# A change to a kernel

A Trainium2 kernel in Tile. Each change is traced through the code before it is run; then its result is given, and at the end why.

## The inputs

From the reference program:

~~~python
D_MODEL = 2048
BATCH = 1
SEQ = 256
DEPTH = 1
CHUNK = 64
N_META = 16
META_PAD = (-N_META) % CHUNK
D_HG = D_MODEL // 2
HG_HEADS = 8
HG_DK = D_HG // HG_HEADS
D_S5 = D_MODEL - D_HG
S5_GROUP = 16
S5_GROUPS = D_S5 // S5_GROUP
S5_STATE = 64
D_IN = 4 * D_HG + D_S5
D_FF = 5632
CONV_W = 3
EPS = 1e-6
F_FLOOR = 1e-6
DT_MIN = 1e-3
DT_MAX = 1e-1
kernel_name = "hymba_hgrn2_s5_convffn_block"
_first_inputs = setup_inputs
_narrow_inputs = setup_inputs
~~~

The reference program's inputs, by name, type and shape:

~~~text
x: float32 [1, 256, 2048]
meta_tokens: float32 [16, 2048]
lb_logits: float32 [1, 1024]
norm_mix: float32 [1, 2048]
w_in: float32 [1, 2048, 5120]
hg_norm: float32 [1, 1024]
s5_lambda_re: float32 [1, 64, 64]
s5_lambda_im: float32 [1, 64, 64]
s5_log_step: float32 [1, 64]
s5_b_re: float32 [1, 64, 64, 16]
s5_b_im: float32 [1, 64, 64, 16]
s5_c_re: float32 [1, 64, 16, 64]
s5_c_im: float32 [1, 64, 16, 64]
s5_d: float32 [1, 1024]
w_glu: float32 [1, 1024, 1024]
b_glu: float32 [1, 1024]
s5_norm: float32 [1, 1024]
w_out: float32 [1, 2048, 2048]
norm_ffn: float32 [1, 2048]
w_ffn_gate: float32 [1, 2048, 5632]
w_ffn_up: float32 [1, 2048, 5632]
ffn_conv_w: float32 [1, 3, 5632]
ffn_conv_b: float32 [1, 5632]
w_ffn_down: float32 [1, 5632, 2048]
final_norm: float32 [2048]
~~~

## The kernel

This version passes the check below. Parts that the changes do not touch are left out, as marked.

~~~python
from contextlib import ExitStack
import numpy as np
import concourse.bass as bass
import concourse.tile as tile
from concourse import mybir
from concourse._compat import with_exitstack
F32 = mybir.dt.float32
F32R = mybir.dt.float32r
I32 = mybir.dt.int32
AF = mybir.ActivationFunctionType
ALU = mybir.AluOpType
PSUM = bass.MemoryType.PSUM
SEQ = 256
NM = 16
T = SEQ + NM
D = 2048
KD = D // 128
DH = 1024
NH = 8
NG = 64
NP = NG // 2
S5P = 64
S5H = 16
FF = 5632
KF = FF // 128
T0 = NM - 2
NPH = 4
TH = T // NPH
K0 = T0 // NPH
NK = TH - K0
NQ = T - T0
NS = NPH * NK
QS = NS - NQ
EPS = 1e-6
FLOOR = 1e-6
ORDER = "u0 h0 u1 h1 u2 h2 u3 h3 g0 g1 g2 g3"
U0 = 16
NWARM = 8
NWARM2 = 10
LATE = 1.003
LEV = [1, 2, 4, 8, 16, 32, 64]
MAGIC = 12582912.0
LOG2E = 1.4426950408889634
LN2_HI = 0.693359375
LN2_LO = -2.12194440e-4
TWO_PI = 6.283185307179586
PI2_A = 6.28125
PI2_B = 1.9350051879882812e-3
PI2_C = TWO_PI - PI2_A - PI2_B
def constants():
    ident = np.eye(128, dtype=np.float32)
    masks = np.zeros((128, len(LEV), 64), np.float32)
    s = np.arange(128)
    for l, h in enumerate(LEV):
        t = np.array([b * 2 * h + h + j for b in range(128 // (2 * h)) for j in range(h)])
        masks[:, l, :] = (s[:, None] // (2 * h) == t[None, :] // (2 * h)) & (s[:, None] % (2 * h) < h)
    misc = np.zeros((128, 34), np.float32)
    misc[:, 7] = 1.0
    misc[:, 15] = (s // S5H) % 2 == 0
    misc[:, 16] = (s // S5H) % 2 == 1
    misc[:, 17] = (s != NM - 1)
    misc[:, 18:26] = (s[:, None] % 32 == np.arange(NH)) & (s[:, None] < 64)
    misc[:, 26:34] = s[:, None] // S5H == np.arange(8)
    return ident, masks.reshape(128, -1), misc
@with_exitstack
def hymba_kernel(ctx: ExitStack, tc: tile.TileContext, x, meta, lb_logits, norm_mix, w_in, hg_norm,
# ... lines 67 to 69 left out
    nc = tc.nc
    act, dve, pool, pe, sp = nc.scalar, nc.vector, nc.gpsimd, nc.tensor, nc.sync
    def fact(dst, src, func=AF.Identity, **kw):
        act.activation(out=dst, in_=src, func=func, **kw)
    def tt(dst, a, b, op, eng=dve):
        eng.tensor_tensor(out=dst, in0=a, in1=b, op=op)
    def ts(dst, a, s1, op0, s2=None, op1=None, eng=dve):
        if op1 is None:
            eng.tensor_scalar(out=dst, in0=a, scalar1=s1, scalar2=None, op0=op0)
        else:
            eng.tensor_scalar(out=dst, in0=a, scalar1=s1, scalar2=s2, op0=op0, op1=op1)
    def stt(dst, a, s, b, op0, op1, **kw):
        dve.scalar_tensor_tensor(out=dst, in0=a, scalar=s, in1=b, op0=op0, op1=op1, **kw)
    class pri:
        def __init__(self, off):
            self.off = int(off * 100000)
        def __enter__(self):
            tc.cur_priority += self.off
        def __exit__(self, *a):
            tc.cur_priority -= self.off
    MUL, ADD, SUB, MAX, MIN = ALU.mult, ALU.add, ALU.subtract, ALU.max, ALU.min
    const = ctx.enter_context(tc.tile_pool(name="const", bufs=1))
    xnp = ctx.enter_context(tc.tile_pool(name="xn", bufs=1))
    wrp = ctx.enter_context(tc.tile_pool(name="wr", bufs=3))
    wsp = ctx.enter_context(tc.tile_pool(name="ws", bufs=3))
    resp = ctx.enter_context(tc.tile_pool(name="res", bufs=1))
    ident = const.tile([128, 128], F32, name="ident")
    masks = const.tile([128, len(LEV), 64], F32, name="masks")
    misc = const.tile([128, 34], F32, name="misc")
    ones = const.tile([128, 128], F32, name="ones")
    onehot = misc[:, 0:15]
    def rsqrt(p, src, shape, scale, nm, eps=EPS, tags=None):
        tg = tags or (nm + "v", nm + "y", nm + "t")
        v = p.tile(shape, F32, tag=tg[0], name=nm + "v")
        y = p.tile(shape, F32, tag=tg[1], name=nm + "y")
        t = p.tile(shape, F32, tag=tg[2], name=nm + "t")
        ts(v, src, scale, MUL, eps, ADD)
        ts(t.bitcast(I32), v.bitcast(I32), 1, ALU.logical_shift_right)
        ts(y.bitcast(I32), t.bitcast(I32), -1, MUL, 0x5F3759DF, ADD)
        for _ in range(3):
            tt(t, y, y, MUL)
            stt(t, v, -0.5, t, MUL, MUL)
            stt(y, t, 1.5, y, ADD, MUL)
        return y
    def wload(src, parts=1):
        raw = wrp.tile([128, 2, 1024], F32, tag="raw", name="raw")
        if parts == 2:
            for a in range(2):
                sp.dma_start(out=raw[:, a].rearrange("p (a n) -> p a n", n=src.shape[2]), in_=src[:, 4 * a:4 * a + 4])
            return raw
        sp.dma_start(out=raw.rearrange("p a n -> p (a n)").rearrange("p (a n) -> p a n", n=src.shape[2]), in_=src)
        return raw
    early = []
    deps = []
    def wunit(src):
        with pri(-4):
            return wsplit(early.pop(0), (dve, pool), 2, deps.pop(0)) if early else wsplit(wload(src))
    def wsplit(raw, eng=(dve, dve), parts=1, dep=None):
        res = []
        n = 1024 // parts
        for hf in range(2):
            hi = wsp.tile([128, 1024], F32R, tag="whi", name="whi")
            lo = wsp.tile([128, 1024], F32R, tag="wlo", name="wlo")
            if dep is not None and dep[hf] is not None:
                act.copy(out=hi[:, 0:1], in_=dep[hf])
            for i in range(parts):
                c = slice(i * n, (i + 1) * n)
                act.copy(out=hi[:, c], in_=raw[:, hf, c])
                tt(lo[:, c], raw[:, hf, c], hi[:, c].bitcast(F32), SUB, eng[max(hf, i)])
            res.append((hi, lo))
        return res
    def colunit(w, k, c):
        return w[k * 1024:(k + 1) * 1024, c * 256:(c + 1) * 256].rearrange("(a p) n -> p a n", p=128)
    wpri = [1]
    def mm3(accs, units, rhs, n0, n1):
        last = len(units) - 1
        for ui, (u, k0) in enumerate(units):
            for hf, (hi, lo) in enumerate(u):
                for m in range(2):
                    for k in range(4):
                        kt = k0 + hf * 4 + k
                        lh = hi[:, k * 256 + m * 128:k * 256 + m * 128 + 128]
                        ll = lo[:, k * 256 + m * 128:k * 256 + m * 128 + 128]
                        first = ui == 0 and hf == 0 and k == 0
                        end = ui == last and hf == 1 and k == 3
                        xh, xl = rhs(kt)
                        with pri(wpri[0]):
                            pe.matmul(accs[m], lh, xh[:, n0:n1], start=first, stop=False)
                            pe.matmul(accs[m], lh, xl[:, n0:n1], start=False, stop=False)
                            pe.matmul(accs[m], ll, xh[:, n0:n1], start=False, stop=end)
    xh = xnp.tile([128, KD, T], F32R, tag="xh", name="xh")
    xl = xnp.tile([128, KD, T], F32R, tag="xl", name="xl")
    vcol = const.tile([128, 100], F32, name="vcol")
    ccol = const.tile([128, 132], F32, name="ccol")
    V_LB, V_HG, V_D, V_BG, V_S5, V_FFN, V_CB = 0, 8, 16, 24, 32, 40, 56
    lbc = const.tile([128, 2, NH], F32, name="lbc")
    pmms = ExitStack()
    pmm = pmms.enter_context(tc.tile_pool(name="pmm", bufs=3, space=PSUM))
    pa = ExitStack()
    pbu = pa.enter_context(tc.tile_pool(name="pbu", bufs=1, space=PSUM))
    py = pa.enter_context(tc.tile_pool(name="py", bufs=1, space=PSUM))
    psc = pa.enter_context(tc.tile_pool(name="psc", bufs=1, space=PSUM))
    ptp = pa.enter_context(tc.tile_pool(name="ptp", bufs=1, space=PSUM))
    s5s_ = ExitStack()
    s5p = s5s_.enter_context(tc.tile_pool(name="s5", bufs=1))
    ogp = s5s_.enter_context(tc.tile_pool(name="og", bufs=1))
    prs = ExitStack()
    prm = prs.enter_context(tc.tile_pool(name="prm", bufs=1))
    xs = ExitStack()
    xin = xs.enter_context(tc.tile_pool(name="xin", bufs=1))
    tc.cur_priority -= 900000
    xt = [xin.tile([128, D], F32, name=f"x{b}") for b in range(2)]
    xm = xin.tile([NM, D], F32, name="xm")
    sca = ogp.tile([128, NH * NQ], F32, tag="gs", name="sca")
    scb = ogp.tile([128, NH * NQ], F32, tag="oT", name="scb")
    nrow = scb[0:KD, 256:384]
    xT = resp.tile([128, KD, T], F32, name="xT")
    hT = xT[:, :, T0:T]
    tc.cur_priority -= 900000
    sp.dma_start(out=ident, in_=c_ident)
    sp.dma_start(out=xm, in_=meta)
    HD = D // 2
    vrow = scb[0:100, 0:128]
    srow = scb[0:96, 128:256]
    lrow = prm.tile([96, 2], F32, name="lrow")
    crow = prm.tile([66, 2, 128], F32, name="crow")
# ... lines 196 to 210 left out
    sp.dma_start(out=misc, in_=c_misc)
    sp.dma_start(out=masks, in_=c_masks.rearrange("p (l n) -> p l n", n=64))
    early.append(wload(colunit(w_in, 1, U0)))
    junk = xin.tile([128, D], mybir.dt.bfloat16, name="junk")
    junk2 = xin.tile([128, D], mybir.dt.bfloat16, name="junk2")
    epst = const.tile([128, 1], F32, name="epst")
    dve.memset(epst, EPS)
    def sqrt_rs(src, n, nm, p=prm):
        v, r, y, t = (p.tile([128, 1], F32, name=nm + c) for c in "vryt")
        fact(r[:n], src, AF.Sqrt, scale=1.0 / D, bias=epst[:n])
        ts(v[:n], src, 1.0 / D, MUL, EPS, ADD)
        dve.reciprocal(out=y[:n], in_=r[:n])
        stt(t[:n], y[:n], v[:n], y[:n], MUL, MUL)
        stt(y[:n], t[:n], -3.0, y[:n], ADD, MUL)
        return y[:n]
    def row_rs(a, n, parts, nm):
        ss = prm.tile([128, 2 * parts], F32, name=nm + "ss")
        tot = prm.tile([128, 1], F32, name=nm + "st")
        w = D // (2 * parts)
        for i in range(parts):
            c0, c1 = slice(2 * i * w, (2 * i + 1) * w), slice((2 * i + 1) * w, (2 * i + 2) * w)
            fact(junk[:n, c0], a[:, c0], AF.Square, accum_out=ss[:n, 2 * i:2 * i + 1])
            stt(junk2[:n, c1], a[:, c1], 1.0, a[:, c1], MUL, MUL, accum_out=ss[:n, 2 * i + 1:2 * i + 2])
        dve.tensor_reduce(out=tot[:n], in_=ss[:n], axis=mybir.AxisListType.X, op=ADD)
        return sqrt_rs(tot[:n], n, nm)
    warm = prm.tile([1, 1], F32, name="warm")
    dve.memset(warm, 1.0)
    fact(warm, warm, AF.Sqrt)
    wps = pmm.tile([128, 128], F32, tag="mm", name="wps")
    for _ in range(NWARM):
        pe.matmul(wps, ident, ident, start=True, stop=True)
    rbp = [pmm.tile([128, NM + 128], F32, tag="mm", name=f"rbp{b}") for b in range(2)]
    rbs = xin.tile([128, T], F32, name="rbs")
    def spread(r, n, ps):
        pe.matmul(ps, r.to_broadcast([n, 128]), ident[0:n, 0:n], start=True, stop=True)
    rm = row_rs(xm, NM, 1, "rm")
    rb = [None, None]
    for b in range(2):
        rb[b] = row_rs(xt[b], 128, 2, f"rb{b}")
        if b == 0:
            spread(rm, NM, rbp[0][:, 0:NM])
            spread(rb[0], 128, rbp[0][:, NM:])
            act.copy(out=rbs[:, 0:NM + 128], in_=rbp[0])
        else:
            spread(rb[1], 128, rbp[1][:, 0:128])
# ... lines 256 to 258 left out
        for i in range(4):
            pp, tg = ((pbu, "bu"), (py, "y"), (psc, "sc"), (pbu, "bu"))[i]
            xps = pp.tile([128, 4, 128], F32, tag=tg, name="xps")
# ... lines 262 to 268 left out
        if b == 0:
            xps = ptp.tile([128, KD, NM], F32, tag="tp", name="xps")
# ... lines 271 to 273 left out
            gm = prm.tile([128, KD], F32, name="gm")
            gps = ptp.tile([128, KD], F32, tag="tp", name="gps")
# ... lines 276 to 280 left out
    for kt in range(KD):
        xn = xin.tile([128, T], F32, tag="xn", name="xn", bufs=4)
        stt(xn, xT[:, kt], gm[:, kt:kt + 1], rbs, MUL, MUL)
        act.copy(out=xh[:, kt, :], in_=xn)
# ... lines 285 to 287 left out
    vps = ptp.tile([128, 100], F32, tag="tp", name="vps")
# ... lines 289 to 292 left out
    def st(nm, p=prm, tag=None):
        return p.tile([128, NP], F32, tag=tag or nm, name=nm)
    dve.tensor_copy(out=srow[64:96].rearrange("p (g q) -> p g q", g=2),
                    in_=lrow[64:96].unsqueeze(2).to_broadcast([32, 2, S5P]))
    sps = ptp.tile([128, 96], F32, tag="tp", name="sps")
# ... lines 298 to 336 left out
    pw = s5p.tile([128, 9, 2, NP], F32, name="pw")
# ... lines 338 to 357 left out
    dve.reciprocal(out=den, in_=den)
# ... lines 359 to 367 left out
    le = prm.tile([128, NH], F32, name="le")
    lg = vcol[:, V_LB:V_LB + NH]
    tt(lz, lg, lg, SUB)
    lq = prm.tile([128, NH], F32, name="lq")
    fact(lq, lz, AF.Sigmoid, scale=-1.0)
    fact(le, lz, AF.Sigmoid)
    dve.reciprocal(out=lq, in_=lq)
    tt(le, le, lq, MUL)
    dve.reciprocal(out=lz, in_=le)
# ... lines 377 to 380 left out
    def square(d_, a_):
        stt(pt, pw[:, a_, 1], -2.0, pw[:, a_, 1], MUL, MUL)
        stt(pw[:, d_, 1], pw[:, a_, 0], 2.0, pw[:, a_, 1], MUL, MUL)
        ts(pw[:, d_, 0], pt, 1.0, ADD)
    for a_ in range(6):
        square(a_ + 1, a_)
    p2 = [prm.tile([128, 2, NP], F32, name=f"p2{i}") for i in range(2)]
# ... lines 388 to 392 left out
    a2 = s5p.tile([128, 2, NP], F32, name="a2")
    tt(a2, pw[:, 1], r2.unsqueeze(1).to_broadcast([128, 2, NP]), MUL)
    ew = s5p.tile([128, NP, 3, 17], F32, name="ew")
# ... lines 396 to 400 left out
    cpc = s5p.tile([128, NP, NPH, 2, S5H], F32, name="cpc")
    for ri, c in enumerate((c_re, c_im)):
        sp.dma_start(out=craw[:, ri], in_=c.rearrange("o (b g) h p -> (o g h) b p", b=8))
        act.copy(out=cx[ri], in_=craw[:, ri].unsqueeze(2).to_broadcast([128, 8, 2, S5P]))
    for hb in range(2):
        for ri in range(2):
            tp = ptp.tile([128, 4, 128], F32, tag="tp", name="ctp")
            with pri(LATE):
              for b in range(4):
                pe.transpose(tp[:, b], cx[ri][:, hb * 4 + b].rearrange("p a b -> p (a b)"), ident)
            for g in range(2):
                pr = slice(64 * g, 64 * g + 64)
# ... lines 413 to 416 left out
    for lv, n in ((2, 1), (3, 2), (4, 4), (5, 8)):
        cb = pw[:, lv, 0].unsqueeze(2).unsqueeze(3).to_broadcast([128, NP, 2, n])
        sb = pw[:, lv, 1].unsqueeze(2).unsqueeze(3).to_broadcast([128, NP, 2, n])
        tt(et2[:, :, :, 0:n], ew[:, :, 1:3, 0:n], cb, MUL)
        tt(et3[:, :, :, 0:n], ew[:, :, 0:2, 0:n], sb, MUL)
        tt(ew[:, :, 1:3, n:2 * n], et2[:, :, :, 0:n], et3[:, :, :, 0:n], ADD)
        fact(ew[:, :, 0, n:2 * n], ew[:, :, 2, n:2 * n], AF.Copy, scale=-1.0)
    act.copy(out=ew[:, :, 1:3, 16:17].rearrange("p j s b -> p s (j b)"), in_=pw[:, 6])
    fact(ew[:, :, 0, 16:17].rearrange("p j b -> p (j b)"), pw[:, 6, 1], AF.Copy, scale=-1.0)
    def c_kinds(hb):
        hs_ = slice(16 * hb, 16 * hb + 16)
        cv = cpc[:, hs_]
        for d_, s_, n, (ar, ai) in ((0, 3, 1, (zr, zi)), (1, 0, 1, (abr, xi)), (2, 0, 2, (a2[:, 0], a2[:, 1]))):
            t_ = [sca[:, 1024 * i:1024 * i + 512 * n].rearrange("p (j k r h) -> p j k r h", k=n, r=2, h=S5H)
                  for i in range(2)]
            for z, w in zip(t_, (ar, ai)):
                tt(z.rearrange("p j k r h -> p j (k r h)"), cv[:, :, s_:s_ + n].rearrange("p j k r h -> p j (k r h)"),
                   w[:, hs_].unsqueeze(2).to_broadcast([128, 16, 32 * n]), MUL)
            tt(cv[:, :, d_:d_ + n, 0], t_[0][:, :, :, 0], t_[1][:, :, :, 1], ADD)
            tt(cv[:, :, d_:d_ + n, 1], t_[0][:, :, :, 1], t_[1][:, :, :, 0], SUB)
    c_kinds(0)
    cpt = [s5p.tile([128, 4, NPH, 2, 2, S5H], F32, name=f"cp{i}") for i in range(2)]
    r4t = [s5p.tile([128, 2, 4, TH], F32, name=f"r4t{i}") for i in range(1)]
    for z_ in r4t + cpt:
        pool.memset(z_, 0.0)
    cps = ptp.tile([128, 132], F32, tag="tp", name="cps")
    with pri(LATE):
        for a in range(2):
            pe.transpose(cps[:, 66 * a:66 * (a + 1)], crow[:, a], ident[0:66, 0:66])
    act.copy(out=ccol, in_=cps)
    hgs = ExitStack()
    hgp = hgs.enter_context(tc.tile_pool(name="hg", bufs=1))
    s5ws = ExitStack()
    s5w = s5ws.enter_context(tc.tile_pool(name="s5w", bufs=2))
    ysb = s5p.tile([128, 8, NPH, TH], F32, name="ysb")
    def s5_b(j):
        js = slice(4 * j, 4 * j + 4)
        bp = s5w.tile([128, NPH, 2, 4, S5H], F32, tag="bp", name="bp", bufs=1)
        for ri, b in enumerate((b_re, b_im)):
            sp.dma_start(out=bp[:, 3, ri], in_=b[0, j * 8:(j + 1) * 8].rearrange("(j g) p h -> (g p) j h", g=2))
        for n, ar, ai in ((1, abr[:, js], xi[:, js]), (2, a2[:, 0, js], a2[:, 1, js])):
            src, dst = bp[:, 4 - n:4], bp[:, 4 - 2 * n:4 - n]
            t1 = s5w.tile([128, 2, 2, 4, S5H], F32, tag="bt1", name="bt1", bufs=1)
            t2 = s5w.tile([128, 2, 2, 4, S5H], F32, tag="bt2", name="bt2", bufs=1)
            for t, a in ((t1, ar), (t2, ai)):
                tt(t[:, 0:n].rearrange("p s r j h -> p (s r) j h"), src.rearrange("p s r j h -> p (s r) j h"),
                   a.unsqueeze(1).unsqueeze(3).to_broadcast([128, 2 * n, 4, S5H]), MUL, pool)
            f = lambda z, r: z[:, 0:n, r].rearrange("p s j h -> p s (j h)")
            tt(f(dst, 0), f(t1, 0), f(t2, 1), SUB, pool)
            tt(f(dst, 1), f(t1, 1), f(t2, 0), ADD, pool)
        cp = cpt[j % 2]
        for g in range(2):
            pr = slice(64 * g, 64 * g + 64)
            act.copy(out=cp[pr, :, :, :, g, :].rearrange("p j k r h -> p (j k r) h"),
                     in_=cpc[pr, js].rearrange("p j k r h -> p (j k r) h"))
        bt = s5w.tile([128, 4, 128], F32, tag="bt", name="bt", bufs=1)
        bq = s5w.tile([128, 2, 2, 2, S5H, NPH], F32, tag="bq", name="bq", bufs=1)
        for k in range(2):
            act.copy(out=bq[:, k].rearrange("p r i h s -> p (r i) h s"),
                     in_=bp[:, :, :, k:4:2].rearrange("p s r i h -> p (r i) h s"))
        tp = ptp.tile([128, 4, 128], F32, tag="tp", name="btp")
        for k in range(4):
            pe.transpose(tp[:, k], bq[:, k % 2, k // 2].rearrange("p i h s -> p (i h s)"), ident)
        act.copy(out=bt, in_=tp)
        ktp = ptp.tile([128, 3, S5H], F32, tag="tp", name="ktp")
        for ri in range(2):
            for q in range(4):
                pe.matmul(ktp[32 * q:32 * q + 32], cp[:, q, 0, ri].rearrange("p g h -> p (g h)"),
                          bp[:, 1:4, ri, q], start=(ri == 0), stop=(ri == 1), skip_group_check=True)
        kz = s5w.tile([128, 3, 128], F32, tag="kz", name="kz", bufs=1)
        kw = s5w.tile([128, 3, 8, S5H], F32, tag="bq", name="kw", bufs=1)
        tt(kw, ktp.unsqueeze(2).to_broadcast([128, 3, 8, S5H]),
           misc[:, 26:34].unsqueeze(1).unsqueeze(3).to_broadcast([128, 3, 8, S5H]), MUL)
        tp = ptp.tile([128, 3, 128], F32, tag="tp", name="kwp")
        for k in range(3):
            pe.transpose(tp[:, k], kw[:, k].rearrange("p g h -> p (g h)"), ident)
        act.copy(out=kz, in_=tp)
        return bt, kz, cp
    def s5_u(j, ps):
        pv = ps.rearrange("p (k s) -> p s k", s=NPH)
        act.copy(out=ysb[:, j], in_=pv)
    def s5_split(j):
        R = s5w.tile([128, 2, 2, TH], F32, tag="R", name="R")
        for q in range(4):
            h = 64 * (q // 2)
            for g in range(2):
                c = 32 * q + 16 * g
                sp.dma_start(out=R[h:h + 64, q % 2, g], in_=ysb[c:c + 16, j])
        return (R,)
    def s5_rot(j):
        W = s5w.tile([128, 3, 4, TH], F32, tag="W", name="W", bufs=1)
        P = s5w.tile([128, 2, 2, 4 * TH], F32, tag="P", name="P", bufs=1)
        js = slice(4 * j, 4 * j + 4)
        act.copy(out=W[:, :, :, 0:17], in_=ew[:, js].rearrange("p j c b -> p c j b"))
        for lv, n in ((7, 17), (8, 34)):
            c, sn = (pw[:, lv, i, js].unsqueeze(1).unsqueeze(3).to_broadcast([128, 2, 4, n]) for i in range(2))
            tmp, tmq = (P[:, i].rearrange("p b (j n) -> p b j n", j=4) for i in range(2))
            tt(tmp[:, :, :, 0:n], W[:, 0:2, :, 0:n], sn, MUL)
            tt(tmq[:, :, :, 0:n], W[:, 1:3, :, 0:n], c, MUL)
            tt(W[:, 1:3, :, n:2 * n], tmq[:, :, :, 0:n], tmp[:, :, :, 0:n], ADD)
            fact(W[:, 0, :, n:2 * n], W[:, 2, :, n:2 * n], AF.Copy, scale=-1.0)
        act.copy(out=r4t[0][:, :, :, 1:TH],
                 in_=r4[:, js].unsqueeze(1).unsqueeze(3).to_broadcast([128, 2, 4, TH - 1]))
        return W, P
    def s5_tile(j, R, bt, kz, cp):
        W, P = s5_rot(j)
        bu = pbu.tile([128, 2, 512], F32, tag="bu", name="bu")
        def project(ri, p, i, g):
            h, gr = slice(64 * i, 64 * i + 64), slice(64 * g, 64 * g + 64)
            return pe.matmul(bu[gr, i, (2 * ri + p) * TH:(2 * ri + p + 1) * TH], bt[h, 2 * ri + p, gr], R[h, p, g],
                             start=True, stop=True)
        parts = [(ri, p, i, g) for ri in range(2) for p in (1, 0) for i in (1, 0) for g in (1, 0)]
        with tc.issue_after(project(*parts[0]).ins):
            for a_ in parts[1:]:
                project(*a_)
        def rot(k):
            wv = W[:, 0:2, 2 * k:2 * k + 2] if k is not None else W[:, 0:2]
            n = 2 * TH if k is not None else 4 * TH
            return bass.AP(wv.tensor, wv.offset, [list(wv.ap[0]), [4 * TH, 2], [4 * TH, 2], [1, n]])
        for i in range(2):
            tt(P[:, :, :, 2 * i * TH:2 * (i + 1) * TH], rot(i),
               bu[:, i, 0:4 * TH].rearrange("p (r n) -> p r n", r=2).unsqueeze(1).to_broadcast([128, 2, 2, 2 * TH]), MUL)
        m = s5w.tile([128, 2, 4 * TH], F32, tag="m", name="m", bufs=1)
        tt(m, P[:, :, 0], P[:, :, 1], ADD)
        mf = m.rearrange("p r n -> p (r n)")
        dve.tensor_tensor_scan(out=mf, data0=r4t[0].rearrange("p r j k -> p (r j k)"),
                               data1=mf, initial=0.0, op0=MUL, op1=ADD)
        tt(P, rot(None), m.unsqueeze(1).to_broadcast([128, 2, 2, 4 * TH]), MUL)
        xo = s5w.tile([128, 2, 4, TH], F32, tag="xo", name="xo", bufs=1)
        tt(xo.rearrange("p r j k -> p r (j k)"), P[:, :, 0], P[:, :, 1], ADD)
        yps = py.tile([128, NPH, TH], F32, tag="y", name="yps")
        for k in range(3):
            pe.matmul(yps[:, k:3], kz[:, 2 - k], ysb[:, j, 0:3 - k], start=(k == 0), stop=False, skip_group_check=True)
        for p in (3, 0, 1, 2):
            o, c, n0 = (0, 0, 0) if p == 3 else (1, p + 1, 1)
            for ri in range(2):
                for q in range(4):
                    pe.matmul(yps[32 * q:32 * q + 32, p, n0:TH], cp[:, q, c, ri].rearrange("p g h -> p (g h)"),
                              xo[:, ri, q, 0:TH - n0], start=False, stop=(ri == 1), skip_group_check=True)
        stt(ysb[:, j], ysb[:, j], vcol[:, V_D + j:V_D + j + 1], yps, MUL, ADD)
        yv = ysb[:, j, :, K0:TH]
        gq = s5w.tile([128, NPH, NK], F32, tag="gq", name="gq", bufs=1)
        fact(gq, yv, AF.Square, scale=0.044715 ** 0.5)
        stt(gq, gq, 1.0, yv, ADD, MUL)
        fact(gq, gq, AF.Sigmoid, scale=2.0 * (2.0 / np.pi) ** 0.5)
        tt(yv, yv, gq, MUL)
    oT = ogp.tile([128, NH, NQ], F32, tag="oT", name="oT")
    gs = ogp.tile([128, NH, NQ], F32, tag="gs", name="gs")
    kts = [hgp.tile([128, 4, 128], F32, name=f"kt{i}") for i in range(2)]
    for k in kts:
        pool.memset(k, 0.0)
    def hg_f(h0, accs):
        f = hgp.tile([128, 2, T], F32, tag="PP", name="PP")
        k = hgp.tile([128, 2, T], F32, tag="k", name="k")
        for m in range(2):
            h = h0 + m
            fact(k[:, m], accs[m], AF.Sigmoid, scale=-1.0)
            fact(f[:, m], accs[m], AF.Sigmoid)
            fact(f[:, m], f[:, m], AF.Identity, scale=lbc[:, 1, h:h + 1], bias=lbc[:, 0, h:h + 1])
        ts(f, f, FLOOR, MAX)
        return f, k
    def hg_q(h0, accs):
        q = hgp.tile([128, 2, NQ], F32, tag="q", name="q")
        sg = hgp.tile([128, 2, NQ], F32, tag="sg", name="sg")
        for m in range(2):
            fact(sg[:, m], accs[m], AF.Sigmoid)
            stt(q[:, m], accs[m], lbc[:, 1, h0 + m:h0 + m + 1], sg[:, m], MUL, MUL)
        return q
    def hg_i(accs):
        iv = hgp.tile([128, 2, T], F32, tag="iv", name="iv")
        for m in range(2):
            act.copy(out=iv[:, m], in_=accs[m])
        tp = ptp.tile([128, 4, 128], F32, tag="tp", name="vtp")
        for m in range(2):
            for b in range(2):
                pe.transpose(tp[:, m * 2 + b], iv[:, m, NM + b * 128:NM + (b + 1) * 128], ident)
        v = hgp.tile([128, 4, 128], F32, tag="v", name="v")
        act.copy(out=v, in_=tp)
        tp = ptp.tile([128, 4, 128], F32, tag="tp", name="vtp")
        for m in range(2):
            pe.transpose(tp[0:NM, m], iv[:, m, 0:NM], ident)
        vm = hgp.tile([NM, 2, 128], F32, tag="vm", name="vm")
        act.copy(out=vm, in_=tp[0:NM, 0:2])
        return v, vm
    def hg_g(h0, accs):
        sg = hgp.tile([128, 2, NQ], F32, tag="sg", name="sg")
        for m in range(2):
            fact(sg[:, m], accs[m], AF.Sigmoid)
            stt(gs[:, h0 + m], accs[m], vcol[:, V_HG + h0 + m:V_HG + h0 + m + 1], sg[:, m], MUL, MUL)
    def hg_group(h0, f, k, q, v, vm):
        S = hgp.tile([128, 4, 128], F32, tag="S", name="S")
        SP = hgp.tile([128, 2, T], F32, tag="SP", name="SP")
        pool.memset(SP, 1.0)
        ps = psc.tile([128, 4, 128], F32, tag="sc", name="dps")
        for m in range(2):
            for b in range(2):
                pe.matmul(ps[:, m * 2 + b], k[:, m, NM + 128 * b:NM + 128 * (b + 1)],
                          q[:, m, 2 + 128 * b:2 + 128 * (b + 1)], start=True, stop=True)
        tt(S, ps, ident.unsqueeze(1).to_broadcast([128, 4, 128]), MUL)
        q4 = q[:, :, 2:NQ]
        for l, h in enumerate(LEV):
            nb = 256 // (2 * h)
            qh = hgp.tile([128, 2, nb, h], F32, tag="qh", name="qh", bufs=3)
            tt(qh, q4.rearrange("p m (n s t) -> p m n s t", s=2, t=h)[:, :, :, 1],
               f[:, :, NM:T].rearrange("p m (n s t) -> p m n s t", s=2, t=h)[:, :, :, 1], MUL)
            if h == 1:
                lhs = [k[:, m, NM + 128 * b:NM + 128 * (b + 1)] for m in range(2) for b in range(2)]
            else:
                kt = kts[l % 2]
                tt(kt.rearrange("p (m b) t -> p m (b t)", b=2).rearrange("p m (n s t) -> p m n s t", s=2, t=h)[:, :, :, 0],
                   k[:, :, NM:T].rearrange("p m (n s t) -> p m n s t", s=2, t=h)[:, :, :, 0],
                   SP[:, :, NM:T].rearrange("p m (n s t) -> p m n s t", s=2, t=h)[:, :, :, 0], MUL)
                lhs = [kt[:, i] for i in range(4)]
            ps = psc.tile([128, 4, 64], F32, tag="sc", name="lps")
            qf = qh.rearrange("p m n t -> p (m n t)")
            if h >= 32:
                for b0 in range(0, 128, 2 * h):
                    for i in range(4):
                        pe.matmul(ps[b0:b0 + h, i, 0:h], lhs[i][:, b0:b0 + h],
                                  qf[:, 64 * i + b0 // 2:64 * i + b0 // 2 + h], start=True, stop=True)
                    act.copy(out=S[b0:b0 + h, :, b0 + h:b0 + 2 * h], in_=ps[b0:b0 + h, :, 0:h])
            else:
                for i in range(4):
                    pe.matmul(ps[:, i], lhs[i], qf[:, 64 * i:64 * (i + 1)], start=True, stop=True)
                nb1 = 128 // (2 * h)
                mk = masks[:, l].bitcast(I32).rearrange("p (n t) -> p n t", t=h)
                dve.copy_predicated(
                    out=S.rearrange("p b (n s t) -> p b n s t", s=2, t=h)[:, :, :, 1],
                    mask=mk.unsqueeze(1).to_broadcast([128, 4, nb1, h]),
                    data=ps.rearrange("p b (n t) -> p b n t", t=h))
            t0 = 0 if 2 * h <= NM else NM
            fv = f[:, :, t0:T].rearrange("p m (n s t) -> p m n s t", s=2, t=h)
            sv = SP[:, :, t0:T].rearrange("p m (n s t) -> p m n s t", s=2, t=h)
            n = (T - t0) // (2 * h)
            tt(sv[:, :, :, 0], sv[:, :, :, 0], fv[:, :, :, 1, h - 1:h].to_broadcast([128, 2, n, h]), MUL)
            tt(fv[:, :, :, 1], fv[:, :, :, 1], fv[:, :, :, 0, h - 1:h].to_broadcast([128, 2, n, h]), MUL)
        return S, SP
    def hg_cross(h0, f, f15, k, q, v, vm, S, SP):
        kx = hgp.tile([128, 2, 128], F32, tag="qh", name="kx", bufs=3)
        tt(kx, k[:, :, NM:NM + 128], SP[:, :, NM:NM + 128], MUL)
        km = hgp.tile([128, 2, NM], F32, tag="km", name="km")
        tt(km, k[:, :, 0:NM], SP[:, :, 0:NM], MUL)
        qm = hgp.tile([128, 2, NQ], F32, tag="qm", name="qm")
        qx = hgp.tile([128, 2, 128], F32, tag="qh", name="qx", bufs=3)
        tt(qm[:, :, 2:130], q[:, :, 2:130], f[:, :, NM:NM + 128], MUL)
        tt(qx, q[:, :, 130:NQ], f[:, :, NM + 128:T], MUL)
        tt(qm[:, :, 130:NQ], qx, f[:, :, NM + 127:NM + 128].to_broadcast([128, 2, 128]), MUL)
        tt(qm[:, :, 0:1], q[:, :, 0:1], f15, MUL)
        dve.tensor_copy(out=qm[:, :, 1:2], in_=q[:, :, 1:2])
        ps = psc.tile([128, 2, 128], F32, tag="sc", name="xps")
        for m in range(2):
            pe.matmul(ps[:, m], kx[:, m], qx[:, m], start=True, stop=True)
        sx = hgp.tile([128, 2, 128], F32, tag="sx", name="sx")
        act.copy(out=sx, in_=ps)
        sm = hgp.tile([NM, 2, NQ], F32, tag="iv", name="sm")
        for m in range(2):
            ps = psc.tile([128, NQ], F32, tag="sc", name="mps")
            pe.matmul(ps[0:NM], km[:, m], qm[:, m], start=True, stop=True)
            act.copy(out=sm[:, m, 1:NQ], in_=ps[0:NM, 1:NQ])
            ts(sm[:, m, 0:1], ps[0:NM, 0:1], misc[0:NM, 17:18], MUL)
        for m in range(2):
            ps = psc.tile([128, NQ], F32, tag="sc", name="ops")
            pe.matmul(ps, vm[:, m], sm[:, m], start=True, stop=False)
            pe.matmul(ps[:, 2:130], v[:, 2 * m], S[:, 2 * m], start=False, stop=False)
            pe.matmul(ps[:, 130:NQ], v[:, 2 * m], sx[:, m], start=False, stop=False)
            pe.matmul(ps[:, 130:NQ], v[:, 2 * m + 1], S[:, 2 * m + 1], start=False, stop=True)
            act.copy(out=oT[:, h0 + m], in_=ps)
    def chunk(w, c, n0=0):
        units = [(wunit(colunit(w, k, c)), k * 8) for k in range(2)]
        accs = [pmm.tile([128, T - n0], F32, tag="mm", name="acc") for _ in range(2)]
        mm3(accs, units, lambda kt: (xh[:, kt], xl[:, kt]), n0, T)
        return accs
    def do_u(c):
        accs = chunk(w_in, 16 + c)
        with pri(-3):
            for m in range(2):
                s5_u(2 * c + m, accs[m])
        for m in range(2):
            s5_tile(2 * c + m, *s5_split(2 * c + m), *s5_b(2 * c + m))
        if c == 1:
            c_kinds(1)
    def do_h(g):
        accs = chunk(w_in, 4 + g)
        with pri(-3):
            f, k = hg_f(2 * g, accs)
            f15 = hgp.tile([128, 2, 1], F32, tag="f15", name="f15")
            dve.reciprocal(out=f15, in_=f[:, :, NM - 1:NM])
        accs = chunk(w_in, g, T0)
        with pri(-3):
# ... lines 706 to 709 left out
        with pri(-2):
            S, SP = hg_group(2 * g, f, k, q, v, vm)
            hg_cross(2 * g, f, f15, k, q, v, vm, S, SP)
    def do_g(c):
        accs = chunk(w_in, 12 + c, T0)
        with pri(-3):
            hg_g(2 * c, accs)
# ... lines 717 to 720 left out
    tlp = tls.enter_context(tc.tile_pool(name="tl", bufs=1))
    gh = tlp.tile([128, 8, 2 * NS], F32R, name="gh")
    gl = gh[:, :, NS:2 * NS]
    gh = gh[:, :, 0:NS]
    def sp_view(a):
        return a.rearrange("p (s k) -> p s k", s=NPH)
    for j in range(8):
        yv = ysb[:, j, :, K0:TH]
        act.copy(out=sp_view(gh[:, j]), in_=yv)
        tt(sp_view(gl[:, j]), yv, sp_view(gh[:, j]).bitcast(F32), SUB)
    ssum = tlp.tile([128, NS], F32, name="ssum")
    for c in range(4):
        u = [(wunit(colunit(w_glu, 0, c)), 0)]
        accs = [pmm.tile([128, NS], F32, tag="mm", name="acc") for _ in range(2)]
        mm3(accs, u, lambda kt: (gh[:, kt], gl[:, kt]), 0, NS)
        with pri(-3):
            for m in range(2):
                j = 2 * c + m
                sg = tlp.tile([128, NS], F32, tag="sq", name="sgl", bufs=3)
                fact(sg, accs[m], AF.Sigmoid, bias=vcol[:, V_BG + j:V_BG + j + 1])
                yv = ysb[:, j, :, K0:TH]
                tt(yv, yv, sp_view(sg), MUL)
                sq = ssum if j == 0 else tlp.tile([128, NS], F32, tag="sq", name="sq", bufs=3)
                fact(sp_view(sq), yv, AF.Square)
                if j:
                    tt(ssum, ssum, sq, ADD)
    s5s = py.tile([128, NS], F32, tag="y", name="s5s")
    with pri(LATE):
        pe.matmul(s5s, ones, ssum, start=True, stop=True)
    mh = xnp.tile([128, KD, T], F32R, tag="xh", name="mh")
    ml = xnp.tile([128, KD, T], F32R, tag="xl", name="ml")
    with pri(-2):
        hps = psc.tile([8, NQ], F32, tag="sc", name="hps")
        for h in range(NH):
            sq = hgp.tile([128, NQ], F32, tag="qh", name="sq", bufs=3)
            fact(sq, oT[:, h], AF.Square)
            pe.matmul(hps, onehot[:, 7 - h:15 - h], sq, start=(h == 0), stop=(h == NH - 1))
        hrs = rsqrt(hgp, hps, [8, NQ], 1.0 / 128, "rh", tags=("iv", "qm", "v"))
        hr2 = hgp.tile([40, NQ], F32R, tag="SP", name="hr2")
        pool.memset(hr2.bitcast(F32), 0.0)
        act.copy(out=hr2[0:8], in_=hrs)
        tt(hr2[32:40], hrs, hr2[0:8].bitcast(F32), SUB)
        hsel = hgp.tile([40, NH], F32R, tag="f15", name="hsel")
        dve.tensor_copy(out=hsel, in_=misc[0:40, 18:26])
        for h in range(NH):
            tt(oT[:, h], oT[:, h], gs[:, h], MUL)
            bp = psc.tile([128, NQ], F32, tag="sc", name="bps")
            pe.matmul(bp, hsel[:, h:h + 1].to_broadcast([40, 128]), hr2, start=True, stop=True)
            tt(oT[:, h], oT[:, h], bp, MUL)
            act.copy(out=mh[:, h, QS:NS], in_=oT[:, h])
            tt(ml[:, h, QS:NS], oT[:, h], mh[:, h, QS:NS].bitcast(F32), SUB)
    mixr = lambda kt: (mh[:, kt], ml[:, kt])
    for c in range(8):
        u = [(wunit(colunit(w_out, 0, c)), 0)]
        accs = [pmm.tile([128, NQ], F32, tag="mm", name="acc") for _ in range(2)]
# ... lines 776 to 779 left out
    with pri(-2):
        rs5 = rsqrt(tlp, s5s, [128, NS], 1.0 / DH, "rf")
        for j in range(8):
            yv = ysb[:, j, :, K0:TH]
            stt(yv, yv, vcol[:, V_S5 + j:V_S5 + j + 1], sp_view(rs5), MUL, MUL)
            mhv, mlv = (a[:, 8 + j, 0:NS].rearrange("p (k s) -> p s k", s=NPH) for a in (mh, ml))
            act.copy(out=mhv, in_=yv)
            tt(mlv, yv, mhv.bitcast(F32), SUB)
    tls.close()
# ... lines 789 to 793 left out
    pf = pfs.enter_context(tc.tile_pool(name="pf", bufs=5, space=PSUM))
    fip = ctx.enter_context(tc.tile_pool(name="fi", bufs=1))
    ffp = ctx.enter_context(tc.tile_pool(name="ff", bufs=1))
    f1s = ExitStack()
    f1p = f1s.enter_context(tc.tile_pool(name="f1", bufs=1))
    hsum = f1p.tile([128, NQ], F32, name="hsum")
    fh = fip.tile([128, KD, NQ], F32R, name="fh")
    fl = fip.tile([128, KD, NQ], F32R, name="fl")
    for c in range(8):
        u = [(wunit(colunit(w_out, 1, c)), 8)]
        accs = [pmm.tile([128, NQ], F32, tag="mm", name="acc") for _ in range(2)]
        mm3(accs, u, mixr, QS, NS)
        for m in range(2):
            kt = 2 * c + m
            g = vcol[:, V_FFN + kt:V_FFN + kt + 1]
            tt(hT[:, kt], hT[:, kt], accs[m], ADD)
# ... lines 810 to 813 left out
            else:
                sq = f1p.tile([128, NQ], F32, tag="sq", name="sq", bufs=2)
                fact(sq, hT[:, kt], AF.Square)
                tt(hsum, hsum, sq, ADD)
    hs = pmm.tile([128, NQ], F32, tag="mm", name="hs")
# ... lines 819 to 821 left out
    rsb = const.tile([128, NQ], F32, name="rsb")
    dve.tensor_copy(out=rsb, in_=rh_)
    at = ffp.tile([128, KF, SEQ], F32, name="at")
    fw = f1p
    ffr = lambda kt: (fh[:, kt], fl[:, kt])
    for c in range(FF // 256):
        accs = [pf.tile([128, NQ], F32, tag="f", name="ga") for _ in range(2)]
        mm3(accs, [(wunit(colunit(w_gate, k, c)), k * 8) for k in range(2)], ffr, 0, NQ)
        for m in range(2):
            j = 2 * c + m
            a = fw.tile([128, NQ], F32, tag="a", name="a", bufs=2)
            b = fw.tile([128, SEQ], F32, tag="b", name="b", bufs=2)
# ... lines 834 to 840 left out
        accs = [pf.tile([128, NQ], F32, tag="f", name="ua") for _ in range(2)]
# ... lines 842 to 849 left out
    dp = ctx.enter_context(tc.tile_pool(name="dp", bufs=2))
    pd = ctx.enter_context(tc.tile_pool(name="pd", bufs=1, space=PSUM))
    gfin = dp.tile([128, D], F32, name="gfin", bufs=1)
    sp.dma_start(out=gfin, in_=final_norm.rearrange("(o n) -> o n", o=1).to_broadcast([128, D]))
    ts(gfin, gfin, -0.5, MUL)
    dps = [[pd.tile([128, 512], F32, name=f"d{t}{n}") for n in range(4)] for t in range(2)]
# ... lines 856 to 861 left out
    NT = 3
    thl = [xnp.tile([128, 2, D], F32R, tag=t, name="t" + t) for t in ("xh", "xl")]
    dhl = [dp.tile([128, D], F32R, name=f"dhl{i}", bufs=1) for i in range(2)]
    def act_split(j):
        ah = dp.tile([128, SEQ], F32R, tag="ah", name="ah", bufs=NT)
        al = dp.tile([128, SEQ], F32R, tag="al", name="al", bufs=NT)
        act.copy(out=ah, in_=at[:, j])
        tt(al, at[:, j], ah.bitcast(F32), SUB)
        return ah, al
    def down_mm(a, w, t, n, end):
        tk = slice(t * 128, (t + 1) * 128)
        (ah, al), (hi, lo) = a, w(n)
        pe.matmul(dps[t][n], ah[:, tk], hi, start=False, stop=False, skip_group_check=True)
        pe.matmul(dps[t][n], al[:, tk], hi, start=False, stop=False, skip_group_check=True)
        pe.matmul(dps[t][n], ah[:, tk], lo, start=False, stop=end, skip_group_check=True)
# ... lines 877 to 884 left out
    for i in range(NT):
        j = KF - NT + i
        with pri(-4):
            raw = wrp.tile([128, D], F32, tag="raw", name="raw")
# ... lines 889 to 895 left out
    for t in range(2):
        sacc = dp.tile([128, 4], F32, tag="sacc", name="sacc")
        obs = []
        for n in range(4):
            for i, (a, w) in enumerate(last):
                down_mm(a, w, t, n, i == NT - 1)
            jk = dp.tile([128, 512], mybir.dt.bfloat16, tag="jk", name="jk")
            fact(jk, dps[t][n], AF.Square, accum_out=sacc[:, n:n + 1])
            obs.append(dp.tile([128, 512], F32, tag="ob", name="ob", bufs=5))
            if n < 3:
                tt(obs[n], dps[t][n], gfin[:, n * 512:(n + 1) * 512], MUL)
        stot = dp.tile([128, 1], F32, tag="stot", name="stot")
# ... lines 908 to 921 left out
_INS = ['x', 'meta_tokens', 'lb_logits', 'norm_mix', 'w_in', 'hg_norm', 's5_lambda_re', 's5_lambda_im',
# ... lines 923 to 925 left out
def kernel(**inputs):
# ... lines 927 to 930 left out
    def add(name, a):
        arrays[name] = a
        args.append(nc.dram_tensor(name, a.shape, mybir.dt.from_np(a.dtype), kind="ExternalInput").ap())
# ... lines 934 to 938 left out
    args.append(nc.dram_tensor("out_0", (SEQ, D), F32, kind="ExternalOutput").ap())
# ... lines 940 to 944 left out
~~~

## The check

Each version is built for the chip and then run in the instruction-level simulator with its race detector on. The run must end, and the outputs must be finite and agree with the reference within bounds. A version can fail by a data race, a semaphore race, a deadlock, NaN or inf, wrong values, a read of memory that it has not written, or a refusal by the build. The simulator fills memory that was never written with NaN and refuses most reads of bytes that still belong to an earlier tile. Tile gives a tile its slot at its first write; tiles of one tag take their slots in the order in which the code first writes them, while other ready work may be reordered; a deadlock over slots is found when the kernel is built.

## Change 1, to the kernel above

~~~diff
--- before.py
+++ after.py
@@ -39,6 +39,7 @@
 NWARM2 = 10
 LATE = 1.003
 LEV = [1, 2, 4, 8, 16, 32, 64]
+MBLK = 4
 MAGIC = 12582912.0
 LOG2E = 1.4426950408889634
 LN2_HI = 0.693359375
@@ -49,11 +50,12 @@
 PI2_C = TWO_PI - PI2_A - PI2_B
 def constants():
     ident = np.eye(128, dtype=np.float32)
-    masks = np.zeros((128, len(LEV), 64), np.float32)
+    masks = np.zeros((128, 5, 64), np.float32)
     s = np.arange(128)
-    for l, h in enumerate(LEV):
+    masks[:, 0:2] = ((s[:, None] // MBLK == s[None, :] // MBLK) & (s[:, None] <= s[None, :])).reshape(128, 2, 64)
+    for l, h in enumerate((4, 8, 16)):
         t = np.array([b * 2 * h + h + j for b in range(128 // (2 * h)) for j in range(h)])
-        masks[:, l, :] = (s[:, None] // (2 * h) == t[None, :] // (2 * h)) & (s[:, None] % (2 * h) < h)
+        masks[:, 2 + l, :] = (s[:, None] // (2 * h) == t[None, :] // (2 * h)) & (s[:, None] % (2 * h) < h)
     misc = np.zeros((128, 34), np.float32)
     misc[:, 7] = 1.0
     misc[:, 15] = (s // S5H) % 2 == 0
@@ -94,7 +96,7 @@
     wsp = ctx.enter_context(tc.tile_pool(name="ws", bufs=3))
     resp = ctx.enter_context(tc.tile_pool(name="res", bufs=1))
     ident = const.tile([128, 128], F32, name="ident")
-    masks = const.tile([128, len(LEV), 64], F32, name="masks")
+    masks = const.tile([128, 5, 64], F32, name="masks")
     misc = const.tile([128, 34], F32, name="misc")
     ones = const.tile([128, 128], F32, name="ones")
     onehot = misc[:, 0:15]
@@ -563,7 +565,8 @@
     oT = ogp.tile([128, NH, NQ], F32, tag="oT", name="oT")
     gs = ogp.tile([128, NH, NQ], F32, tag="gs", name="gs")
     kts = [hgp.tile([128, 4, 128], F32, name=f"kt{i}") for i in range(2)]
-    for k in kts:
+    S = hgp.tile([128, 4, 128], F32, name="S")
+    for k in kts + [S]:
         pool.memset(k, 0.0)
     def hg_f(h0, accs):
         f = hgp.tile([128, 2, T], F32, tag="PP", name="PP")
@@ -604,52 +607,57 @@
             fact(sg[:, m], accs[m], AF.Sigmoid)
             stt(gs[:, h0 + m], accs[m], vcol[:, V_HG + h0 + m:V_HG + h0 + m + 1], sg[:, m], MUL, MUL)
     def hg_group(h0, f, k, q, v, vm):
-        S = hgp.tile([128, 4, 128], F32, tag="S", name="S")
         SP = hgp.tile([128, 2, T], F32, tag="SP", name="SP")
         pool.memset(SP, 1.0)
+        def halves(a, h, t0=NM):
+            return a[:, :, t0 - (T - a.shape[2]):].rearrange("p m (n s t) -> p m n s t", s=2, t=h)
+        def widen(h):
+            t0 = 0 if 2 * h <= NM else NM
+            fv, sv = halves(f, h, t0), halves(SP, h, t0)
+            n = (T - t0) // (2 * h)
+            if h == 1:
+                act.copy(out=sv[:, :, :, 0], in_=fv[:, :, :, 1])
+            else:
+                tt(sv[:, :, :, 0], sv[:, :, :, 0], fv[:, :, :, 1, h - 1:h].to_broadcast([128, 2, n, h]), MUL)
+            tt(fv[:, :, :, 1], fv[:, :, :, 1], fv[:, :, :, 0, h - 1:h].to_broadcast([128, 2, n, h]), MUL)
+        widen(1)
+        widen(2)
+        kt = kts[0]
+        qt, rv = (hgp.tile([128, 2, 256], F32, tag=t_, name=n_) for t_, n_ in (("sg", "qt"), ("qm", "rv")))
+        dve.reciprocal(out=rv, in_=SP[:, :, NM:T])
+        tt(kt.rearrange("p (m b) t -> p m (b t)", b=2), k[:, :, NM:T], SP[:, :, NM:T], MUL)
+        tt(qt, q[:, :, 2:NQ], rv, MUL)
         ps = psc.tile([128, 4, 128], F32, tag="sc", name="dps")
         for m in range(2):
             for b in range(2):
-                pe.matmul(ps[:, m * 2 + b], k[:, m, NM + 128 * b:NM + 128 * (b + 1)],
-                          q[:, m, 2 + 128 * b:2 + 128 * (b + 1)], start=True, stop=True)
-        tt(S, ps, ident.unsqueeze(1).to_broadcast([128, 4, 128]), MUL)
-        q4 = q[:, :, 2:NQ]
-        for l, h in enumerate(LEV):
+                pe.matmul(ps[:, m * 2 + b], kt[:, m * 2 + b], qt[:, m, 128 * b:128 * (b + 1)], start=True, stop=True)
+        dve.copy_predicated(out=S, mask=masks[:, 0:2].bitcast(I32).rearrange("p a t -> p (a t)").unsqueeze(1)
+                            .to_broadcast([128, 4, 128]), data=ps)
+        for l, h in enumerate((4, 8, 16, 32, 64)):
             nb = 256 // (2 * h)
             qh = hgp.tile([128, 2, nb, h], F32, tag="qh", name="qh", bufs=3)
-            tt(qh, q4.rearrange("p m (n s t) -> p m n s t", s=2, t=h)[:, :, :, 1],
-               f[:, :, NM:T].rearrange("p m (n s t) -> p m n s t", s=2, t=h)[:, :, :, 1], MUL)
-            if h == 1:
-                lhs = [k[:, m, NM + 128 * b:NM + 128 * (b + 1)] for m in range(2) for b in range(2)]
-            else:
-                kt = kts[l % 2]
-                tt(kt.rearrange("p (m b) t -> p m (b t)", b=2).rearrange("p m (n s t) -> p m n s t", s=2, t=h)[:, :, :, 0],
-                   k[:, :, NM:T].rearrange("p m (n s t) -> p m n s t", s=2, t=h)[:, :, :, 0],
-                   SP[:, :, NM:T].rearrange("p m (n s t) -> p m n s t", s=2, t=h)[:, :, :, 0], MUL)
-                lhs = [kt[:, i] for i in range(4)]
+            tt(qh, halves(q, h)[:, :, :, 1], halves(f, h)[:, :, :, 1], MUL)
+            kt = kts[(l + 1) % 2]
+            tt(halves(kt.rearrange("p (m b) t -> p m (b t)", b=2), h)[:, :, :, 0],
+               halves(k, h)[:, :, :, 0], halves(SP, h)[:, :, :, 0], MUL)
             ps = psc.tile([128, 4, 64], F32, tag="sc", name="lps")
             qf = qh.rearrange("p m n t -> p (m n t)")
             if h >= 32:
                 for b0 in range(0, 128, 2 * h):
                     for i in range(4):
-                        pe.matmul(ps[b0:b0 + h, i, 0:h], lhs[i][:, b0:b0 + h],
+                        pe.matmul(ps[b0:b0 + h, i, 0:h], kt[:, i, b0:b0 + h],
                                   qf[:, 64 * i + b0 // 2:64 * i + b0 // 2 + h], start=True, stop=True)
                     act.copy(out=S[b0:b0 + h, :, b0 + h:b0 + 2 * h], in_=ps[b0:b0 + h, :, 0:h])
             else:
                 for i in range(4):
-                    pe.matmul(ps[:, i], lhs[i], qf[:, 64 * i:64 * (i + 1)], start=True, stop=True)
+                    pe.matmul(ps[:, i], kt[:, i], qf[:, 64 * i:64 * (i + 1)], start=True, stop=True)
                 nb1 = 128 // (2 * h)
-                mk = masks[:, l].bitcast(I32).rearrange("p (n t) -> p n t", t=h)
+                mk = masks[:, 2 + l].bitcast(I32).rearrange("p (n t) -> p n t", t=h)
                 dve.copy_predicated(
                     out=S.rearrange("p b (n s t) -> p b n s t", s=2, t=h)[:, :, :, 1],
                     mask=mk.unsqueeze(1).to_broadcast([128, 4, nb1, h]),
                     data=ps.rearrange("p b (n t) -> p b n t", t=h))
-            t0 = 0 if 2 * h <= NM else NM
-            fv = f[:, :, t0:T].rearrange("p m (n s t) -> p m n s t", s=2, t=h)
-            sv = SP[:, :, t0:T].rearrange("p m (n s t) -> p m n s t", s=2, t=h)
-            n = (T - t0) // (2 * h)
-            tt(sv[:, :, :, 0], sv[:, :, :, 0], fv[:, :, :, 1, h - 1:h].to_broadcast([128, 2, n, h]), MUL)
-            tt(fv[:, :, :, 1], fv[:, :, :, 1], fv[:, :, :, 0, h - 1:h].to_broadcast([128, 2, n, h]), MUL)
+            widen(h)
         return S, SP
     def hg_cross(h0, f, f15, k, q, v, vm, S, SP):
         kx = hgp.tile([128, 2, 128], F32, tag="qh", name="kx", bufs=3)
~~~

### Trace

1. Hunks in order.
 - `MBLK = 4` is added.
 - `constants()` builds 5 mask planes instead of 7: planes 0 and 1 form one 128x128 mask, and planes 2..4 serve h = 4, 8, 16.
 - The `masks` tile becomes [128, 5, 64].
 - `S` moves out of `hg_group`. It becomes one hgp tile, cleared once by `pool.memset(k, 0.0)`.
 - `hg_group` gains `halves` and `widen`. It runs `widen(1)` and `widen(2)` first and takes `qt` on tag "sg" and `rv` on tag "qm". `kts[0]` is filled whole, then 4 matmuls go into `ps` on tag "sc" and one `copy_predicated` writes `S`.
 - The level loop shrinks to h = 4..64, with `kt = kts[(l + 1) % 2]`, and ends in `widen(h)`.

2. Mask shapes. `(s[:, None] // MBLK == s[None, :] // MBLK) & (s[:, None] <= s[None, :])` is 128x128, and `.reshape(128, 2, 64)` fits `masks[:, 0:2]`. Row s, column t is 1 when both lie in one block of 4 and s <= t. For h=4, t has 16 blocks of 4 = 64 entries, as plane 2 needs; h=16 gives 4 blocks of 16 = 64. The DRAM array is 128x320. The load `c_masks.rearrange("p (l n) -> p l n", n=64)` gives l=5, equal to the tile. `add` takes `a.shape` from the array; the lines calling it are left out. The read `masks[:, 2 + l]` goes up to l=2, plane 4, in bounds; h=32 and h=64 take the other branch.

3. `halves` offsets. The slice starts at `t0 - (T - a.shape[2])`, with T=272. For f, k and SP (272 columns) it starts at 16. For q (258 columns) it starts at 16-14 = 2, the old `q[:, :, 2:NQ]`. For the rearranged kt (256 columns) it starts at 0. With t0=0 on f it starts at 0. All lengths are 256 or 272; 272 divides by 2, 4, 8 and 16, and h=16 switches to t0=16 because 32 > NM. These are the old views.

4. Does `widen(1)` equal the removed h=1 update? The old line multiplied SP, filled with 1.0, by f at odd positions; with h=1 the broadcast is one wide. The copy puts f[2n+1] into SP[2n] for n=0..135, the same value. It reads odd f before the following `tt(fv[:, :, :, 1], ...)` rewrites it: an ACT read followed by a DVE write on tile f, which Tile orders from its access history. Odd SP stays 1.0 from `pool.memset(SP, 1.0)`, also ordered against the copy. The shape is [128,2,136,1] on both sides.

5. Values after `widen(2)` on block 0..3: after h=1, SP = f1, 1, f3, 1, with f[1]=f0f1 and f[3]=f2f3. Then SP[0:2] is multiplied by f[3], giving f1f2f3, f2f3, f3, 1. So SP_s is the product of f after s to the block end, and SP_s/SP_t for s <= t is the product of f over s+1..t. That is the decay the diagonal, h=1 and h=2 passes made. On the diagonal SP cancels, leaving k·q to rounding.

6. Could the reciprocal overflow, or a masked entry become inf? `ts(f, f, FLOOR, MAX)` keeps each f >= 1e-6, so SP >= about 1e-18 and `rv` <= 1e18. A masked entry s=3, t=0 is k·1·q·1e18 summed over 128 rows: for q of moderate size about 1e21, far below 3e38. Wanted entries are separate dot products, each term with relative rounding error only, and huge entries sit in other (s,t) cells. `copy_predicated` selects and does not multiply by zero, so large cells never mix in. SP near 1e-18 is also far above fp32 underflow. No loss appears.

7. Is every cell of the persistent `S` right in the second group? Cells s > t are never selected: mask 0 demands s <= t, levels 4, 8 and 16 pick s in a first half and t in the second, and the ACT copies for h=32 write rows b0..b0+31, columns b0+32..b0+63 for b0 = 0 and 64; h=64 writes rows 0..63, columns 64..127. The memset zeros therefore survive there. Cells s <= t fall in exactly one of: same block of 4, or the unique level splitting them (4, 8, 16, 32, 64). Each group rewrites all of them, so no old value remains. `hg_cross` reads `S[:, 2*m]` and `S[:, 2*m+1]`; the next group's DVE and ACT writes come after those PE reads through Tile's tracked write-after-read.

8. Stale content in `kts`. `kts[0]` is written over 256 columns per m: m=0 covers slots 0 and 1, matching lhs `kt[:, m * 2 + b]`. Loop parity: h=4 on kts[1], h=8 on kts[0], h=16 on kts[1], h=32 on kts[0], h=64 on kts[1]. Only first halves are refreshed; second halves keep finite older k·SP, or zero from the memset. Those give output rows with s in a second half, which the masks drop for h <= 16. For h=32 the lhs slice is `kt[:, i, b0:b0 + h]`, exactly the refreshed half. The PE read of kts[0] for `dps` precedes the h=8 overwrite as a tracked dependency.

9. Level order. For h=4 the old loop used f and SP after the h=1 and h=2 updates; now `widen(1)` and `widen(2)` precede it, and `widen(h)` closes each trip after qh and kt are formed. After h=64 f and SP carry all seven widenings, as `hg_cross` expects. `f15` is taken in do_h before `hg_group`, so from unwidened f.

10. Can the shared tags lock? Pool hgp has bufs=1. "sg": in `hg_q` its last reader is the stt making q, and `qt` needs q, so the old sg ends first. `qt` ends at the four `dps` matmuls. The following "sg" comes in the next `hg_q` or `hg_g`, later in the code, and nothing reads `qt` then. "qm": `rv` ends at `tt(qt, ...)`; `qm` in `hg_cross` is first written afterwards. The previous group's qm ends at its `mps` matmuls, which do not need `rv`. A tag held in one group is thus always released by work earlier in code than the next writer. The middle of do_h is left out, but hg_group's arguments fix that q exists before it. No hold-and-wait cycle remains.

11. Slot sizes. `qt` and `rv` are 2·256·4 = 2048 bytes, below the 2064 of sg and qm. `S` stays 2048 bytes under its own name, and masks shrink by 512 bytes. `dps` is 4·128·4 = 2048 bytes, one bank, as before.

12. Operand legality. `reciprocal` is DVE SBUF to SBUF. `copy_predicated` has data in PSUM, mask and out in SBUF, so one PSUM tensor input. The int32 mask is a bitcast of fp32 1.0, nonzero; it broadcasts with step 0 to [128,4,128], matching `S` and `ps`. The 128 mask columns are contiguous, so `p (a t)` merges. Lhs and rhs of the matmul are fp32 with 128 partitions. Each `start=True, stop=True` group closes before the next opens, so clearing bits in the shared bank does not matter: the Trainium skill states that the clear touches bits, not data.

13. Name binding. `hg_group` no longer assigns `S`, so it reads the outer tile and returns it; do_h's `S` is local. `h` and `t0` are parameters inside the helpers, and `fv` in `widen` is local. f, SP and q are taken from the call arguments.

14. Weighing. No fault was found. The riskiest new access is the masked write into an `S` that is zeroed only once, together with the 1/SP factor. It is closed by the mask/level partition of all cells s <= t and by `ts(f, f, FLOOR, MAX)`, which bounds 1/SP near 1e18. The forecast is a pass, with leftover doubt about the unprinted lines and value tolerance.

Verdict before the run: it passes the check (chance of passing: 88 in 100).

### Result

The version passed the check.

## Why change 1 passed

A near version produced NaN or inf:

~~~text
NonfiniteError: dps_1391 has 311 nonfinite elements, 0.47454833984375%
~~~

From that version to this one:

~~~diff
--- before.py
+++ after.py
@@ -40,5 +40,5 @@
 LATE = 1.003
 LEV = [1, 2, 4, 8, 16, 32, 64]
-MBLK = 8
+MBLK = 4
 MAGIC = 12582912.0
 LOG2E = 1.4426950408889634
@@ -51,8 +51,8 @@
 def constants():
     ident = np.eye(128, dtype=np.float32)
-    masks = np.zeros((128, 4, 64), np.float32)
+    masks = np.zeros((128, 5, 64), np.float32)
     s = np.arange(128)
     masks[:, 0:2] = ((s[:, None] // MBLK == s[None, :] // MBLK) & (s[:, None] <= s[None, :])).reshape(128, 2, 64)
-    for l, h in enumerate((8, 16)):
+    for l, h in enumerate((4, 8, 16)):
         t = np.array([b * 2 * h + h + j for b in range(128 // (2 * h)) for j in range(h)])
         masks[:, 2 + l, :] = (s[:, None] // (2 * h) == t[None, :] // (2 * h)) & (s[:, None] % (2 * h) < h)
@@ -97,5 +97,5 @@
     resp = ctx.enter_context(tc.tile_pool(name="res", bufs=1))
     ident = const.tile([128, 128], F32, name="ident")
-    masks = const.tile([128, 4, 64], F32, name="masks")
+    masks = const.tile([128, 5, 64], F32, name="masks")
     misc = const.tile([128, 34], F32, name="misc")
     ones = const.tile([128, 128], F32, name="ones")
@@ -625,13 +625,7 @@
         kt = kts[0]
         qt, rv = (hgp.tile([128, 2, 256], F32, tag=t_, name=n_) for t_, n_ in (("sg", "qt"), ("qm", "rv")))
-        h = MBLK // 2
-        ktv = kt.rearrange("p (m b) t -> p m (b t)", b=2)
-        for sd, a in ((0, SP), (1, f)):
-            av = halves(a, h)[:, :, :, sd]
-            dve.reciprocal(out=halves(rv, h)[:, :, :, sd], in_=av)
-        for sd, a in ((0, SP), (1, f)):
-            av, iv_ = halves(a, h)[:, :, :, sd], halves(rv, h)[:, :, :, sd]
-            tt(halves(qt, h)[:, :, :, sd], halves(q, h)[:, :, :, sd], (iv_, av)[sd], MUL)
-            tt(halves(ktv, h)[:, :, :, sd], halves(k, h)[:, :, :, sd], (av, iv_)[sd], MUL)
+        dve.reciprocal(out=rv, in_=SP[:, :, NM:T])
+        tt(kt.rearrange("p (m b) t -> p m (b t)", b=2), k[:, :, NM:T], SP[:, :, NM:T], MUL)
+        tt(qt, q[:, :, 2:NQ], rv, MUL)
         ps = psc.tile([128, 4, 128], F32, tag="sc", name="dps")
         for m in range(2):
@@ -640,6 +634,5 @@
         dve.copy_predicated(out=S, mask=masks[:, 0:2].bitcast(I32).rearrange("p a t -> p (a t)").unsqueeze(1)
                             .to_broadcast([128, 4, 128]), data=ps)
-        widen(h)
-        for l, h in enumerate((8, 16, 32, 64)):
+        for l, h in enumerate((4, 8, 16, 32, 64)):
             nb = 256 // (2 * h)
             qh = hgp.tile([128, 2, nb, h], F32, tag="qh", name="qh", bufs=3)
~~~

The easiest break is the ratio trick: `dve.reciprocal(out=rv, in_=SP[:, :, NM:T])` feeds `qt`, and the `dps` matmuls compute all 128x128 cells, including those the mask later drops. `ts(f, f, FLOOR, MAX)` keeps f at 1e-6 or more. After `widen(1)` and `widen(2)`, SP is a product of at most three f, so 1/SP stays near 1e18 at most. `kt` is k·SP with SP at most about 1, so a dropped cell stays far below fp32's 3.4e38 for moderate q.

The near version used `MBLK = 8`, centred on the block's middle. Its first-half columns took q/SP (up to 1e18), and its second-half rows took k/f, where f is a product of up to four gates (1/f up to 1e24). A cell with s in the second half and t in the first then multiplies both factors: up to 1e42, past fp32. Within one block such cells have s > t, and the rest lie across two blocks, so `copy_predicated` would drop them all, but the message names `dps` itself: 311 of 128·512 = 65536 elements, the printed 0.4745%. Which cells these were is likely, not printed. The cap is code arithmetic; that nonfinite values in `dps` fail the run is what the message shows.

The cells with s > t in `S` stay zero from its memset, and every cell with s <= t is rewritten per group.

On a chip. No chip run of this version is shown, and a pass in the simulator leaves that open.

The trace in hindsight. The forecast was right. Step 6 decided it: it bounded 1/SP by 1e18 through the floor and put the worst dropped cell near 1e21, and the near version's overflow shows that this bound is the real margin. Step 7's partition of the s <= t cells and step 8's stale halves of `kts` hold on recount. One detail of step 13 is false, without effect: SP is no call argument but a tile made in `hg_group`, which `widen` reads from the enclosing scope, and `t0` in `widen` is a local, not a parameter. Step 10 rested partly on left-out lines of do_h, and step 2 on unprinted calls of `add`. The result settles, for the simulator, the shared tags "sg" and "qm", the mask load and the value tolerance; how large q really gets is not printed.

To carry over. When a decay ratio is split into a factor and a reciprocal around a matmul, bound the product of the largest factors over every cell computed, masked cells included, from the gate floor and the number of gates multiplied on each side.
